# A change to a kernel

A Trainium2 kernel in Tile. Each change is traced through the code before it is run; then its result is given, and at the end why.

## The inputs

From the reference program:

~~~python
D_MODEL = 1024
BATCH = 1
SEQ = 256
DEPTH = 1
HEAD_DIM = 64
N_FOX_HEADS = 8
N_SB_HEADS = 8
FOX_WIDTH = N_FOX_HEADS * HEAD_DIM
SB_WIDTH = N_SB_HEADS * HEAD_DIM
LRU_WIDTH = D_MODEL
LRU_BLOCKS = 16
LRU_BLOCK_DIM = LRU_WIDTH // LRU_BLOCKS
CONV_WIDTH = 4
LRU_C = 8.0
N_BRANCHES = 3
N_EXPERTS = 32
TOP_K = 4
D_EXPERT = D_MODEL
SWIGLU_LIMIT = 7.0
SWIGLU_ALPHA = 1.702
Q_BLOCK = 128
EXPERT_BLOCK = 256
LN_EPS = 1e-5
DEEPNORM_ALPHA = (2.0 * DEPTH) ** 0.25
DEEPNORM_BETA = (8.0 * DEPTH) ** -0.25
IN_SIZES = (FOX_WIDTH, FOX_WIDTH, FOX_WIDTH, N_FOX_HEADS, SB_WIDTH, SB_WIDTH, SB_WIDTH, LRU_WIDTH, LRU_WIDTH)
IN_SPLITS = tuple(sum(IN_SIZES[:i + 1]) for i in range(len(IN_SIZES) - 1))
D_IN = sum(IN_SIZES)
kernel_name = 'hybrid_fox_stickbreak_rglru_moe_deepnorm'
~~~

The reference program's inputs, by name, type and shape:

~~~text
x: float32 [1, 256, 1024]
c: float32 [1, 1024]
w_ada: float32 [1, 1024, 6144]
b_ada: float32 [1, 6144]
ln1_g: float32 [1, 1024]
ln1_b: float32 [1, 1024]
w_in: float32 [1, 1024, 5128]
b_f: float32 [1, 8]
conv_w: float32 [1, 4, 1024]
conv_b: float32 [1, 1024]
lru_wa: float32 [1, 16, 64, 64]
lru_ba: float32 [1, 1024]
lru_wx: float32 [1, 16, 64, 64]
lru_bx: float32 [1, 1024]
lru_lambda: float32 [1, 1024]
w_gate: float32 [1, 1024, 3072]
b_gate: float32 [1, 3072]
w_pa: float32 [1, 512, 1024]
w_pb: float32 [1, 512, 1024]
w_pc: float32 [1, 1024, 1024]
w_o: float32 [1, 1024, 1024]
ln2_g: float32 [1, 1024]
ln2_b: float32 [1, 1024]
w_router: float32 [1, 1024, 32]
b_router: float32 [1, 32]
w_gu: float32 [1, 32, 1024, 2048]
b_gu: float32 [1, 32, 2048]
w_down: float32 [1, 32, 1024, 1024]
b_down: float32 [1, 32, 1024]
~~~

## The kernel

This version passes the check below. Parts that the changes do not touch are left out, as marked.

~~~python
from contextlib import ExitStack
import concourse.bass as bass
import concourse.tile as tile
from concourse import mybir
from concourse.bass import ds
from concourse._compat import with_exitstack
F32 = mybir.dt.float32
F32R = mybir.dt.float32r
I32 = mybir.dt.int32
U32 = mybir.dt.uint32
AF = mybir.ActivationFunctionType
OP = mybir.AluOpType
AX = mybir.AxisListType
PSUM = bass.MemoryType.PSUM
T = 256
D = 1024
NE = 32
CAP = 64
ALPHA = 2.0 ** 0.25
EPS = 1e-5
NEG = -1e30
BIG = 4096.0
RING = 5
GSLOT = 6
GROUP = 4
PAIR = 2
WB = 3
ADA = "00001" "1" "111000" "0000" "00" "1111" "0111" "01110111" "1111111111"
WFAT = 1
ROUND = (0, 2, 3, 1, 5, 7, 4, 6)
UNITS = ((0, 0), (1, 0), (0, 1), (1, 1), (0, 2), (0, 3), (1, 2), (1, 3))
HOME = {"low": (10, 11, 6, 1), "mid": (2, 3, 7, 8, 12, 4), "m1": (17, 18, 14, 15)}
PARTS = ((slice(0, 4),), (slice(0, 4),), (slice(0, 4),), (slice(0, 2), slice(2, 4)))
C_COND, C_S1, C_CW, C_CB, C_BA, C_BX, C_LAM, C_BG, C_BF, C_S2, C_L1 = 0, 8, 24, 56, 64, 72, 80, 88, 112, 113, 129
N_PCOL = 145
K_ID, K_ONE = 0, 128
K_SU, K_SL, K_MASK, K_I32, K_I64, K_II = 0, 128, 256, 512, 544, 608
N_CST, N_CST2 = 256, 672
@with_exitstack
def hybrid_layer_kernel(ctx: ExitStack, tc: tile.TileContext, a: dict, dbg=None):
    nc = tc.nc
    V, S, PE, POOL = nc.vector, nc.scalar, nc.tensor, nc.gpsimd
    def dump(name, ap):
        if dbg is not None and name in dbg:
            nc.sync.dma_start(dbg[name], ap)
    pers = ctx.enter_context(tc.tile_pool(name="pers", bufs=1))
    span = ctx.enter_context(tc.tile_pool(name="span", bufs=1))
    def banks(pool, sizes):
        return lambda tag, name: pool.tile([128, 512], F32, tag=tag, name=name, bufs=sizes[tag])
    def mm(out, lhsT, rhs, start, stop):
        PE.matmul(out, lhsT, rhs, start=start, stop=stop)
    last_load = [None]
    NOSYNC = mybir.DependencyInfo(mybir.DependencyClass.NoSync, mybir.DependencyReason.DATA)
    def after(i, j):
        tc.add_manual_dep(i.ins, j.ins.name, NOSYNC, reason="order")
        return i
    def load(src, name="raw"):
        r = ring.tile([128, 2048], F32, tag="raw", name=name)
        shape = src.shape
        v = r if len(shape) == 2 else r.rearrange("p (a b) -> p a b", a=shape[1])
        last_load[0] = nc.sync.dma_start(v, src)
        return r
    def load_later(out, src):
        after(nc.sync.dma_start(out, src), last_load[0])
    def halves(n, name):
        w = wp.tile([128, 4096], F32R, tag="w", name=name)
        return w[:, :n], w[:, n:2 * n]
    def split(raw, behind=()):
        wh, wl = halves(2048, "w")
        raws = raw if isinstance(raw, list) else [raw]
        w = 2048 // len(raws)
        for n, r in enumerate(raws):
            c = slice(n * w, (n + 1) * w)
            i = S.activation(wh[:, c], r, AF.Copy)
            j = V.tensor_tensor(wl[:, c], r, wh[:, c].bitcast(F32), op=OP.subtract)
            for ins, b in zip((i, j), behind):
                if b is not None:
                    after(ins, b)
        return wh, wl
    def split_to(hi, lo, src):
        return S.activation(hi, src, AF.Copy), V.tensor_tensor(lo, src, hi.bitcast(F32), op=OP.subtract)
    p1 = ExitStack()
    low = p1.enter_context(tc.tile_pool(name="low", bufs=1))
    ring = p1.enter_context(tc.tile_pool(name="ring", bufs=RING))
    mid = p1.enter_context(tc.tile_pool(name="mid", bufs=1))
    wp = p1.enter_context(tc.tile_pool(name="wp", bufs=WB))
    m1 = p1.enter_context(tc.tile_pool(name="m1", bufs=1))
    pools = {"low": low, "mid": mid, "m1": m1}
    home = {i: pools[n] for n, places in HOME.items() for i in places}
    ps1 = p1.enter_context(tc.tile_pool(name="ps1", bufs=1, space=PSUM))
    bank = banks(ps1, {"g": 2, "a": 2, "b": 2, "m": 2})
    def f4(i, name, dt=F32):
        return home.get(i, m1).tile([128, 1024], dt, tag=f"s{i}", name=name)
    def small(shape, name, dt=F32):
        return m1.tile(shape, dt, tag=name, name=name)
# ... lines 96 to 99 left out
    cst = pers.tile([128, N_CST], F32, name="cst")
# ... lines 101 to 103 left out
    cst2 = pers.tile([128, N_CST2 - K_I32], F32, name="cst2")
    ident = cst[:, K_ID:K_ID + 128]
    ones = cst[:, K_ONE:K_ONE + 128]
    SU, SL = tri[:, :128], tri[:, 128:]
    iota32, iota64, II = cst2[:, 0:32], cst2[:, 32:96], cst2[:, 96:160]
    xs = [span.tile([128, D], F32, tag=f"x{t}", name=f"x{t}") for t in range(2)]
# ... lines 110 to 112 left out
    br = pers.tile([128, NE], F32, name="br")
    def col(c, n=1):
        return pcol[:, c:c + n]
    cond = pers.tile([128, 8], F32, name="cond")
    V_t = pers.tile([128, 8], F32, name="cond_t")
# ... lines 118 to 122 left out
    def four(t):
        return t.rearrange("p (f t) -> p f t", f=4)
    def kt(*tiles):
        return lambda k: tiles[k // 4][:, k % 4, :]
    def ada_acc(vec, acc, halves=False):
        for j in range(4):
            raw = load(a["w_ada"][vec, j]).rearrange("p (k c) -> p k c", k=2)
            n = 2 if halves and j == 3 else 1
            for h in range(n):
                c = slice(h * D // n, (h + 1) * D // n)
                for i in range(2):
                    k = 2 * j + i
                    if k == 0:
                        V.tensor_scalar(acc[:, c], raw[:, i, c], cond[:, 0:1], None, op0=OP.mult)
                    else:
                        V.scalar_tensor_tensor(acc[:, c], raw[:, i, c], cond[:, k:k + 1], acc[:, c],
                                               op0=OP.mult, op1=OP.add)
            yield
    def col_sums(acc, p, h):
        mm(p, acc[:, h * 128:(h + 1) * 128], ones[:, 0:1], True, True)
# ... lines 143 to 155 left out
    sh1 = pers.tile([128, 16], F32, name="sh1")
    V.tensor_tensor(sh1[:, 0:8], pada[:, 0:8], col(C_S1, 8), op=OP.add)
    hh = span.tile([128, 8, T], F32R, tag="hh", name="hh")
    hl = span.tile([128, 8, T], F32R, tag="hl", name="hl")
    for b in range(4):
# ... lines 161 to 169 left out
        split_to(hh[:, k:k + 2, :], hl[:, k:k + 2, :], hf)
    hx = (lambda k: hh[:, k, :], lambda k: hl[:, k, :])
    dump("hf", hh.bitcast(F32))
    def bcast(slot, i, name):
        t = f4(slot, name)
        load_later(t, a["bvec"][i:i + 1, :].to_broadcast([128, D]))
        return t
    def ada_row(vec, out, bi, plus, slot, col_out=None):
# ... lines 178 to 180 left out
        for n in range(2):
            p = bank("m", "pa")
            c = slice(512 * n, 512 * n + 512)
            mm(p, ones, acc[:, c], True, True)
            V.scalar_tensor_tensor(out[:, c], p, plus, out[:, c], op0=OP.add, op1=OP.add)
        if col_out is not None:
            p = bank("m", "pac")
            for h in range(8):
# ... lines 189 to 192 left out
    s2c = pers.tile([128, 16], F32, name="s2c")
    def ada_rest():
        rows["g2p"] = span.tile([128, D], F32, tag="g2p", name="g2p")
        yield from ada_row(5, rows["g2p"], 3, 1.0, 0)
        rows["G2"] = f4(16, "G2")
        yield from ada_row(4, rows["G2"], 2, 1.0, GSLOT, s2c[:, 8:16])
        rows["B2"] = f4(0, "B2")
        yield from ada_row(3, rows["B2"], 1, 0.0, 1, s2c[:, 0:8])
        rows["g1p"] = f4(9, "g1p")
        yield from ada_row(2, rows["g1p"], 0, 1.0, 17)
        V.tensor_scalar(rows["g1p"], rows["g1p"], 0.5, None, op0=OP.mult)
        yield
    rest = ada_rest()
    ada_n = [0]
    def ada_step():
        ada_n[0] += 1
        if ADA[ada_n[0]] == "1":
            next(rest, None)
    def proj_T(w, x, nk, p, off):
        wh, wl = (t.rearrange("p (k c) -> p k c", k=nk) for t in w)
        n = 0
        for u, y in ((wh, x[0]), (wh, x[1]), (wl, x[0])):
            for k in range(nk):
                mm(p, u[:, k, off:off + 128], y(k), n == 0, n == 3 * nk - 1)
                n += 1
    def proj_pair(src):
        w = split(load(src))
        p = bank("g", "pp")
        for f in range(2):
            proj_T(w, hx, 8, p[:, f * T:(f + 1) * T], f * 128)
        return p
    def proj_tok(src):
        wh, wl = (t.rearrange("p (k c) -> p k c", k=8) for t in split(load(src)))
        p = bank("g", "pt")
        for t in range(2):
            n = 0
            for x, w in ((hh, wh), (hl, wh), (hh, wl)):
                for k in range(8):
                    mm(p[:, t * 256:(t + 1) * 256], x[:, k, t * 128:(t + 1) * 128], w[:, k, :],
                       n == 0, n == 23)
                    n += 1
        return p
# ... lines 235 to 251 left out
    cl = pers.tile([128, 8], F32, name="cl")
    cm = pers.tile([128, 8], F32, name="cm")
# ... lines 254 to 258 left out
    cp = pers.tile([128, 8], F32, name="cp")
    cn = pers.tile([128, 8], F32, name="cn")
    V.tensor_scalar(cp, cl, 4.0, None, op0=OP.mult)
    V.tensor_scalar(cn, cl, -4.0, None, op0=OP.mult)
    hb = pers.tile([128, 16], F32, name="hb")
    V.tensor_scalar(hb, col(C_BA, 16), 0.5, None, op0=OP.mult)
    hbg = pers.tile([128, 24], F32, name="hbg")
# ... lines 266 to 268 left out
    def fox(h, qa, ka):
        hs = slice(64 * (h % 2), 64 * (h % 2) + 64)
        ft = h // 2
        p = bank("a", "fs")
# ... lines 273 to 280 left out
        st = m1.tile([128, 8], F32, tag="st", name="st", bufs=4)
# ... lines 282 to 294 left out
    def attend(h, w, v, o):
        hs = slice(64 * (h % 2), 64 * (h % 2) + 64)
        c = slice(64 * h, 64 * h + 64)
        mm(o[hs, :T], v[:, 0, c], w[:, :256], True, False)
        mm(o[hs, 128:T], v[:, 1, c], w[:, 256:384], False, True)
    def forget():
        wfh, wfl = (w.rearrange("p (k c) -> p k c", k=8) for w in halves(1024, "wf"))
        rf = ring.tile([128, 8, 128], F32, tag="raw", name="rf")
# ... lines 303 to 319 left out
        FT = small([128, T], "FT")
        V.memset(fe, 1.0)
        V.tensor_tensor_scan(FT, fe, fy, 0.0, OP.mult, OP.add)
        FS = small([128, T], "FS", F32R)
# ... lines 324 to 327 left out
        Fq = pers.tile([128, 2, 8], F32, name="Fq")
# ... lines 329 to 331 left out
        negid = pers.tile([128, 8], F32R, name="negid")
# ... lines 333 to 348 left out
    def stick(h, qb, kb):
        hs = slice(64 * (h % 2), 64 * (h % 2) + 64)
        ft = h // 2
        p = bank("a", "bs")
        mm(p[:, :256], kb[hs, ft, :128], qb[hs, ft, :], True, True)
        mm(p[:, 256:384], kb[hs, ft, 128:], qb[hs, ft, 128:], True, True)
        n = slice(0, 384)
        l = da[:, h % 2, n]
        S.activation(l, p[:, n], AF.Abs)
# ... lines 358 to 407 left out
    for q in range(2):
        r, i, th = (f4(s, n) for s, n in zip(((7, 8, 9), (0, 1, 17))[q], ("r", "i", "th")))
        lru.append((r, i, th))
        for u in range(2):
            pr, pi = bank("a", "pr"), bank("b", "pi")
            for f in range(2):
                ft = 4 * q + 2 * u + f
                p, c = slice(f * T, f * T + T), slice((2 * u + f) * T, (2 * u + f) * T + T)
                mm(pr[:, p], wab[:, ft, :], xv[q][:, c], True, True)
                mm(pi[:, p], wxb[:, ft, :], xv[q][:, c], True, True)
# ... lines 418 to 422 left out
    for q, (r, i, th) in enumerate(lru):
# ... lines 424 to 427 left out
        for f in range(4):
            c = slice(f * T, f * T + T)
            V.tensor_tensor_scan(th[:, c], r[:, c], i[:, c], 0.0, OP.mult, OP.add)
    mg = [four(f4(2 + q, f"merged{q}")) for q in range(2)]
    def merged(f0):
        return mg[f0 // 4][:, f0 % 4:f0 % 4 + 2, :]
    def project(x, src, nk, i):
        nf = 16 // nk
        w = split(load(src[i]))
        for f2 in range(nf // 2):
            p = bank("g", "pm")
            for f in range(2):
                proj_T(w, x, nk, p[:, f * T:(f + 1) * T], (2 * f2 + f) * 128)
            yield i * nf + 2 * f2, p.rearrange("p (f t) -> p f t", f=2)
# ... lines 442 to 451 left out
    for q, (r, i, th) in enumerate(lru):
# ... lines 453 to 455 left out
        split_to(och, ocl, four(th))
        oc.append((och, ocl))
    dump("oc", oc[0][0].bitcast(F32))
    tgu = f4(18, "tgu").rearrange("p (b c) -> p b c", b=2)
    last_tanh = [None]
    def gate_pair(b, i, out):
        p = proj_pair(a["w_gate"][4 * b + i])
        for f in range(2):
            c = 8 * b + 2 * i + f
            last_tanh[0] = after(S.activation(out[:, f, :], p[:, f * T:(f + 1) * T], AF.Tanh, scale=0.5,
                                              bias=hbg[:, c:c + 1]), end_sqrt)
        ada_step()
    for i in range(4):
        t = tgu[:, i % 2].rearrange("p (f t) -> p f t", f=2)
        gate_pair(0, i, t)
        V.scalar_tensor_tensor(merged(2 * i), t, 1.0, merged(2 * i), op0=OP.add, op1=OP.mult)
    def add_branch(b, x, src, nk):
        for q in range(2):
            tg = four(f4(14 + q, "tg4"))
# ... lines 475 to 477 left out
            for i in range(q * nch, (q + 1) * nch):
                for f0, pv in project(x, src, nk, i):
                    u = tgu[:, (f0 // 2) % 2].rearrange("p (f t) -> p f t", f=2)
                    fq = f0 - 4 * q
# ... lines 482 to 496 left out
    gbc = pers.tile([128, 16], F32, name="gbc")
# ... lines 498 to 511 left out
    for b in range(4):
        f = slice(2 * (b % 2), 2 * (b % 2) + 2)
        split_to(mhl[b // 2][0][:, f, :], mhl[b // 2][1][:, f, :], merged(2 * b))
    mx_ = kt(mhl[0][0], mhl[1][0]), kt(mhl[0][1], mhl[1][1])
    stats = [small([128, 4, 6], f"stats{t}") for t in range(2)]
    lg = small([128, 2, NE], "lg")
    mx = pers.tile([128, 2, 8], F32, name="mx")
    ix = pers.tile([128, 2, 8], U32, name="ix")
    ixf = pers.tile([128, 2, 8], F32, name="ixf")
    gt = pers.tile([128, 2, 4], F32, name="gt")
    sm = pers.tile([128, 4], F32, name="sm")
    sel = pers.tile([128, 2, NE], F32, name="sel")
    gate = pers.tile([128, 2, NE], F32, name="gate")
    pos = pers.tile([128, 2, NE], F32, name="pos")
    h2h = span.tile([128, 2, D], F32R, tag="hh", name="h2h")
    h2l = span.tile([128, 2, D], F32R, tag="hl", name="h2l")
    def exp_ln(i):
        return after(S.preload_act_table_set("natural_log_exp_and_others"), i)
    def norm_cols(st, name, table):
        mv = pers.tile([128, 6], F32, name=name)
        V.bn_aggr(mv[:, 0:2], st)
        V.tensor_scalar(mv[:, 1:2], mv[:, 1:2], EPS, None, op0=OP.add)
        after(S.activation(mv[:, 2:3], mv[:, 1:2], AF.Ln), table)
        S.activation(mv[:, 3:4], mv[:, 2:3], AF.Exp, scale=-0.5)
        V.tensor_tensor(mv[:, 4:5], mv[:, 3:4], mv[:, 3:4], op=OP.mult)
        V.scalar_tensor_tensor(mv[:, 4:5], mv[:, 4:5], mv[:, 1:2], mv[:, 3:4], op0=OP.mult, op1=OP.mult)
        V.tensor_scalar(mv[:, 4:5], mv[:, 4:5], -0.5, None, op0=OP.mult)
        V.scalar_tensor_tensor(mv[:, 3:4], mv[:, 3:4], 1.5, mv[:, 4:5], op0=OP.mult, op1=OP.add)
        return mv
# ... lines 541 to 544 left out
    rT = [f4(14 + t, "rT").rearrange("p (k c) -> p k c", k=8) for t in range(2)]
    h2s = [f4((5, 13)[t], "h2") for t in range(2)]
    def unit(t, j):
        if j not in wo:
            wo[j] = [w.rearrange("p (k c) -> p k c", k=8) for w in split(load(a["w_o"][j]))]
        p = bank("g", "py")
        n = 0
        for x, w in ((mx_[0], wo[j][0]), (mx_[1], wo[j][0]), (mx_[0], wo[j][1])):
            for k in range(8):
                mm(p[:, :256], x(k)[:, t * 128:(t + 1) * 128], w[:, k, :], n == 0, n == 23)
                n += 1
        c = slice(256 * j, 256 * j + 256)
        u = small([128, 256], "uo")
        V.tensor_tensor(u, p[:, :256], g1p[:, c], op=OP.mult)
# ... lines 559 to 565 left out
    def route(t):
# ... lines 567 to 576 left out
        oh = m1.tile([128, 4, NE], F32, tag=f"oh{t}", name="oh")
# ... lines 578 to 586 left out
        for n in range(2):
            c = slice(512 * n, 512 * n + 512)
            V.scalar_tensor_tensor(h2s[t][:, c], xs[t][:, c], mv[:, 0:1], G2[:, c], op0=OP.subtract, op1=OP.mult)
        for n in range(2):
            c = slice(512 * n, 512 * n + 512)
            V.scalar_tensor_tensor(h2s[t][:, c], h2s[t][:, c], mv[:, 3:4], B2[:, c], op0=OP.mult, op1=OP.add)
            split_to(h2h[:, t, c], h2l[:, t, c], h2s[t][:, c])
        V.tensor_scalar(sm[:, t:t + 1], mx[:, t, 0:1], -1.0, None, op0=OP.mult)
        ends[:] = [S.activation(gt[:, t, :], mx[:, t, 0:4], AF.Exp, bias=sm[:, t:t + 1], accum_out=sm[:, 2 + t:3 + t])]
        V.reciprocal(sm[:, t:t + 1], sm[:, 2 + t:3 + t])
        V.tensor_scalar(gt[:, t, :], gt[:, t, :], sm[:, t:t + 1], None, op0=OP.mult)
        V.tensor_tensor(oh, oh, gt[:, t, :, None].to_broadcast([128, 4, NE]), op=OP.mult)
        V.tensor_reduce(gate[:, t, :], oh.rearrange("p j e -> p e j"), axis=AX.X, op=OP.add)
    for t, j in UNITS:
        unit(t, j)
        if j == 3:
            route(t)
    dump("gate", gate)
    dump("pos", pos)
    p1.close()
    m2 = ctx.enter_context(tc.tile_pool(name="m2", bufs=1, reuse_waits="tile"))
    ps2 = ctx.enter_context(tc.tile_pool(name="ps2", bufs=1, space=PSUM, reuse_waits="tile"))
    bank = banks(ps2, {"g": 4, "y": 2, "m": 2})
    def flat(tag, name):
        return m2.tile([128, 512], F32, tag=tag, name=name, bufs={"gs": 2, "y": 3}[tag])
    def big(n, name):
        return m2.tile([128, 4 * D], F32, tag=f"b{n}", name=name)
    for n in range(8):
        big(n, "place")
    m2.tile([128, 2, GROUP, CAP], F32R, tag="P", name="place", bufs=2)
    chunk = [0]
    def place_of(name):
        chunk[0] += 1
        return big(ROUND[(chunk[0] - 1) % len(ROUND)], name)
    def load_chunk(src):
        r = place_of("raw")
        nc.sync.dma_start(r, src.rearrange("p r c -> p (r c)"))
        return r
    def gu_chunk(e, q):
        return load_chunk(a["w_gu"][e, q])
    def down_chunk(e, j):
        return load_chunk(a["w_down"][e, j])
    def pair_tile(name):
        return m2.tile([128, 8, 2, CAP], F32, tag="xg", name=name, bufs=3)
    pair_tile("place")
    ahead = {(0, q): gu_chunk(0, q) for q in range(4)}
    bge = m2.tile([128, NE, 16], F32, name="bge")
    g2c = m2.tile([128, 512], F32, name="g2c")
    rows4 = m2.tile([128, D], F32, name="rows4")
    ahead.update({(1, q): gu_chunk(1, q) for q in range(4)})
    nc.sync.dma_start(bge, a["b_gu_f"])
    for i in range(4):
        nc.sync.dma_start(rows4[32 * i:32 * i + 1, :], a["bvec"][4 + i:5 + i, :])
    acc = xs
    def spread(i, n):
        p = bank("m", "prow")
        mm(p, ones[32 * i:32 * i + 1, :], rows4[32 * i:32 * i + 1, n * 512:(n + 1) * 512], True, True)
        return p
    xg = {}
    def columns_on_halves():
        for n in range(2):
            V.tensor_copy(g2c[64 * n:64 * n + 64, :], g2p[64 * n:64 * n + 64, 512 * n:512 * n + 512])
            yield
    def gather(g):
        es = range(g * GROUP, (g + 1) * GROUP)
        P = m2.tile([128, 2, GROUP, CAP], F32R, tag="P", name="P", bufs=2)
        for t in range(2):
            V.tensor_tensor(P[:, t], iota64[:, None, :].to_broadcast([128, GROUP, CAP]),
                            pos[:, t, es[0]:es[0] + GROUP, None].to_broadcast([128, GROUP, CAP]), op=OP.is_equal)
            yield
        pairs = [pair_tile("xg") for _ in range(GROUP // 2)]
        for i, e in enumerate(es):
            xg[e] = (pairs[i // 2], P, i)
        n = GROUP * CAP
        for k in range(8):
            p = bank("m", "pgx")
            c = slice(k * 128, (k + 1) * 128)
            for i, src in enumerate((h2h, h2l)):
                for t in range(2):
                    mm(p[:, :n], src[:, t, c], P[:, t].rearrange("p e s -> p (e s)"), i == t == 0, i == t == 1)
            for i, x in enumerate(pairs):
                S.activation(x[:, k].rearrange("p e s -> p (e s)"), p[:, i * 2 * CAP:(i + 1) * 2 * CAP], AF.Copy)
            yield
    Gs = {}
    def place(e):
        _, P, i = xg[e]
        pgt = m2.tile([128, 2, 2, CAP], F32, tag="pgt", name="pgt", bufs=1)
        for t in range(2):
            V.tensor_scalar(pgt[:, t], P[:, t, i, None, :].bitcast(F32).to_broadcast([128, 2, CAP]),
                            gate[:, t, e:e + 1], None, op0=OP.mult)
        p = bank("m", "pG")
        for t in range(2):
            PE.transpose(p[:, t * 128:(t + 1) * 128], pgt[:, t].rearrange("p h s -> p (h s)"), ident)
        G = m2.tile([128, T], F32, tag="G", name="G", bufs=3)
        S.activation(G, p[:, :T], AF.Copy)
        Gs[e] = G
        yield
    def lo_hi(n):
        return slice(64 * n, 64 * n + 64)
    def up(e, gu, k):
        x, _, i = xg[e]
        if k % 2 == 0 and (e, k // 2) not in ahead:
            ahead[e, k // 2] = gu_chunk(e, k // 2)
        w = ahead[e, k // 2]
        for n in range(2):
            for h in range(2):
                c = (k % 2) * 2 * D + h * D + n * 512
                mm(gu[n][lo_hi(h), :], x[:, k, i % 2, :], w[:, c:c + 512], k == 0, k == 7)
    def evacuate(gu):
        gs = [flat("gs", "gs") for _ in range(2)]
        for n in range(2):
            S.activation(gs[n], gu[n], AF.Copy)
        return gs
    acts = {}
    def swiglu(e, gs):
        act = m2.tile([128, 8, CAP], F32, tag="act", name="act", bufs=2)
        for n in range(2):
            p = bank("m", "pT")
            for f in range(4):
                PE.transpose(p[:, f * 128:(f + 1) * 128], gs[n][:, f * 128:(f + 1) * 128], ident)
            yield
            pv = p.rearrange("p (f i s) -> p i f s", f=4, i=2)
            t = m2.tile([128, 2, 4, CAP], F32, tag="t", name="t", bufs=1)
            for i in range(2):
                b = bge[:, e, 8 * i + 4 * n:8 * i + 4 * n + 4]
                V.tensor_tensor(t[:, i], pv[:, i], b[:, :, None].to_broadcast([128, 4, CAP]), op=OP.add)
            V.tensor_scalar(t[:, 0], t[:, 0], 7.0, None, op0=OP.min)
            sg = m2.tile([128, 4, CAP], F32, tag="sg", name="sg", bufs=2)
            S.activation(sg, t[:, 0], AF.Sigmoid, scale=1.702)
            yield
            V.tensor_scalar(t[:, 1], t[:, 1], 7.0, -7.0, op0=OP.min, op1=OP.max)
            V.scalar_tensor_tensor(t[:, 1], t[:, 1], 1.0, t[:, 0], op0=OP.add, op1=OP.mult)
            yield
            V.tensor_tensor(act[:, 4 * n:4 * n + 4, :], sg, t[:, 1], op=OP.mult)
            acts[e] = act
            yield
    def down(e, f, yp):
        if f % 4 == 0:
            ahead[e, "d"] = down_chunk(e, f // 4)
        w = ahead[e, "d"]
        for n in range(2):
            c = (f % 4) * D + n * 512
            mm(yp[lo_hi(n), :], acts[e][:, f, :], w[:, c:c + 512], f == 0, f == 7)
    def down_out(yp):
        y = flat("y", "y")
        V.tensor_tensor(y, yp, g2c, op=OP.mult)
        return y
    def load_last():
        e, raw = NE - 1, []
        for n in range(2):
            r = place_of("rawl").rearrange("p (f c) -> p f c", f=8)
            for j in range(2):
                for q in PARTS[2 * n + j]:
                    nc.sync.dma_start(r[:, 4 * j + q.start:4 * j + q.stop, :],
                                      a["w_down"][e, j, :, q, n * 512:(n + 1) * 512])
            raw.append(r)
        return raw
    def down_last(pend, raw):
        e = NE - 1
        yp = [bank("m", f"yp{n}") for n in range(2)]
        p = [[bank("g", f"pC{t}") for t in range(2)] for n in range(2)]
        for n in range(2):
            for i, (G, z) in enumerate(pend):
                for t in range(2):
                    mm(p[n][t], G[lo_hi(n), t * 128:(t + 1) * 128], z[lo_hi(n), :], i == 0, False)
        for n in range(2):
            c = slice(n * 512, (n + 1) * 512)
            for f in range(8):
                mm(yp[n][lo_hi(f % 2), :], acts[e][:, f, :], raw[n][:, f, :], f < 2, f > 5)
            y = flat("y", "yl")
            V.tensor_tensor(y, yp[n], g2p[:, c], op=OP.mult)
            for t in range(2):
                mm(p[n][t], Gs[e][:, t * 128:(t + 1) * 128], y, False, True)
            for t in range(2):
                V.tensor_tensor(acc[t][:, c], acc[t][:, c], p[n][t], op=OP.add)
    def combine(pend):
        for t in range(2):
            p = [bank("m", f"pC{n}") for n in range(2)]
            for i, (G, y) in enumerate(pend):
                for n in range(2):
                    mm(p[n], G[lo_hi(n), t * 128:(t + 1) * 128], y[lo_hi(n), :], i == 0, i == len(pend) - 1)
            yield
            for n in range(2):
                c = slice(n * 512, (n + 1) * 512)
                V.tensor_tensor(acc[t][:, c], acc[t][:, c], p[n], op=OP.add)
            yield
    ovf = {}
    def start_moe():
        for n in range(2):
            c = slice(n * 512, (n + 1) * 512)
            for i, (m, op0, op1) in enumerate(((0, OP.subtract, OP.mult), (3, OP.mult, OP.add))):
                p = spread(i, n)
                for t in range(2):
                    V.scalar_tensor_tensor(acc[t][:, c], acc[t][:, c], mvs[t][:, m:m + 1], p, op0=op0, op1=op1)
                yield
        gTs = m2.tile([NE, T], F32, tag="sg", name="gTs", bufs=2)
# ... lines 783 to 787 left out
        for n in range(2):
            c = slice(n * 512, (n + 1) * 512)
            bd = flat("y", "bd")[:NE]
            S.dma_start(bd, a["b_down"][:, c])
# ... lines 792 to 801 left out
        ov = pers.tile([128, NE], F32, name="ov")
        V.tensor_scalar(ov, pn[:, :NE], CAP + 0.5, None, op0=OP.is_gt)
        rk = pers.tile([128, NE], F32, name="rk")
        V.tensor_tensor_scan(rk, ones[:, :NE], ov, 0.0, OP.mult, OP.add)
        n_ov = pers.tile([128, 1], I32, name="n_ov")
# ... lines 807 to 809 left out
        ol = m2.tile([128, 16, NE], F32, tag="P", name="ol", bufs=2)
        lst = pers.tile([128, 16], F32, name="lst")
        lsi = pers.tile([128, 16], I32, name="lsi")
# ... lines 813 to 820 left out
        go = pers.tile([128, 2, NE], F32, name="go")
        V.tensor_scalar(go, pos, CAP - 0.5, None, op0=OP.is_gt)
        V.tensor_tensor(go, go, gate, op=OP.mult)
        ovf.update(n=n_ov, lst=lst, lsi=lsi, go=go)
        yield
    l2 = []
    def second_rows():
        for i in (2, 3):
            row = pair_tile(f"l2{i}").rearrange("p k e s -> p (k e s)")
            for n in range(2):
                S.activation(row[:, n * 512:(n + 1) * 512], spread(i, n), AF.Copy)
                yield
            l2.append(row)
    side = []
    def step(n):
        while n and side:
            if next(side[0], "end") == "end":
                side.pop(0)
            else:
                n -= 1
    def finish():
        step(10 ** 6)
# ... lines 843 to 845 left out
    for e in range(NE + 1):
# ... lines 847 to 854 left out
        gs = evacuate(gu)
        side.append(swiglu(e, gs))
        side.append(place(e))
        if e == 0:
            side.append(columns_on_halves())
            side.append(start_moe())
            continue
        if e % GROUP == GROUP - 2 and e + 2 < NE:
            side.append(gather(e // GROUP + 1))
        if e == NE - 1:
            side.append(second_rows())
            finish()
        yp = bank("y", "yp")
        for f in range(8):
            down(e - 1, f, yp)
            if f % 2:
                step(3)
        if e == NE - 1:
            raw_last = load_last()
        y = down_out(yp)
        pend.append((Gs[e - 1], y))
        if e < NE - 1 and len(pend) == PAIR:
            side.append(combine(pend))
            pend = []
    l2g, l2b = l2
    st2 = pers.tile([128, 2, 2, 6], F32, name="st2")
    mv2 = pers.tile([128, 2, 6], F32, name="mv2")
    zs = big(0, "zs")[:, :2 * D].rearrange("p (t c) -> p t c", t=2)
    zs = [zs[:, t] for t in range(2)]
    def normalize():
# ... lines 885 to 890 left out
        V.tensor_scalar(var, var, EPS, None, op0=OP.add)
        S.activation(root, var, AF.Sqrt)
        V.reciprocal(inv, root)
        V.tensor_tensor(tmp, inv, inv, op=OP.mult)
        V.tensor_tensor(tmp, tmp, var, op=OP.mult)
        V.tensor_scalar(tmp, tmp, -0.5, 1.5, op0=OP.mult, op1=OP.add)
        V.tensor_tensor(inv, inv, tmp, op=OP.mult)
        for t in range(2):
            for n in range(2):
                c = slice(n * 512, (n + 1) * 512)
                V.scalar_tensor_tensor(zs[t][:, c], acc[t][:, c], mv2[:, t, 0:1], l2g[:, c],
                                       op0=OP.subtract, op1=OP.mult)
    normalize()
    n_over = nc.values_load(ovf["n"][0:1, 0:1], min_val=0, max_val=15)
    with tc.For_i(0, n_over) as it:
        e = nc.values_load(ovf["lsi"][0:1, ds(it, 1)], engines=[mybir.EngineType.SP], min_val=0, max_val=NE - 1)
        gsel = m2.tile([128, 2, NE], F32, name="gsel")
        gcol = m2.tile([128, 2], F32, name="gcol")
        ecol = m2.tile([128, 1], F32, name="ecol")
        V.tensor_copy(ecol, ovf["lst"][:, ds(it, 1)])
        for t in range(2):
            V.scalar_tensor_tensor(gsel[:, t, :], iota32, ecol, ovf["go"][:, t, :], op0=OP.is_equal, op1=OP.mult,
                                   accum_out=gcol[:, t:t + 1])
        be = m2.tile([128, 16], F32, name="be")
        nc.sync.dma_start(be, a["b_gu_e"][ds(e, 1)].rearrange("o p f -> (o p) f"))
        hx = big(1, "h2Tf")[:, :2 * D].rearrange("p (k t) -> p k t", k=8)
        for t in range(2):
            h2 = big(2, "h2f")[:, :D]
            V.tensor_tensor(h2, h2h[:, t, :].bitcast(F32), h2l[:, t, :].bitcast(F32), op=OP.add)
            for b in range(2):
                p = bank("m", "phf")
                for k in range(4):
                    PE.transpose(p[:, k * 128:(k + 1) * 128], h2[:, (4 * b + k) * 128:(4 * b + k + 1) * 128], ident)
                S.activation(hx[:, 4 * b:4 * b + 4, t * 128:(t + 1) * 128],
                             p.rearrange("p (k c) -> p k c", k=4), AF.Copy)
        aT = big(3, "aT")[:, :2 * D].rearrange("p (f t) -> p f t", f=8)
        for c in range(4):
            pgu = []
            for i in range(2):
                rv = big(4 + i, "rawf")[:, :2 * D].rearrange("p (k c) -> p k c", k=8)
                for q in range(4):
                    nc.sync.dma_start(rv[:, 2 * q:2 * q + 2, :],
                                      a["w_gu"][ds(e, 1), q, :, :, i * 1024 + c * 256:i * 1024 + c * 256 + 256]
                                      .rearrange("o p r c -> (o p) r c"))
                p = bank("g", "pfg")
                for f in range(2):
                    for k in range(8):
                        mm(p[:, f * T:(f + 1) * T], rv[:, k, f * 128:(f + 1) * 128], hx[:, k, :], k == 0, k == 7)
                pgu.append(p)
            for f in range(2):
                gus = m2.tile([128, 2, T], F32, tag="t", name="fgu", bufs=1)
                g, u = gus[:, 0], gus[:, 1]
                s = m2.tile([128, T], F32, tag="sg", name="fsg", bufs=2)
                ft = 2 * c + f
                V.tensor_scalar(g, pgu[0][:, f * T:(f + 1) * T], be[:, ft:ft + 1], 7.0, op0=OP.add, op1=OP.min)
                V.tensor_scalar(u, pgu[1][:, f * T:(f + 1) * T], be[:, 8 + ft:9 + ft], 7.0, op0=OP.add, op1=OP.min)
                V.tensor_scalar(u, u, -7.0, 1.0, op0=OP.max, op1=OP.add)
                S.activation(s, g, AF.Sigmoid, scale=1.702)
                V.tensor_tensor(g, g, s, op=OP.mult)
                V.tensor_tensor(aT[:, ft, :], g, u, op=OP.mult)
        py = [[bank("g", f"py{t}{n}") for n in range(2)] for t in range(2)]
        for j in range(4):
            rv = big(6 + j % 2, "rawd")[:, :2 * D].rearrange("p (r c) -> p r c", r=2)
            nc.sync.dma_start(rv, a["w_down"][ds(e, 1), j // 2, :, 2 * (j % 2):2 * (j % 2) + 2, :]
                              .rearrange("o p r c -> (o p) r c"))
            for rr in range(2):
                f = 2 * j + rr
                for t in range(2):
                    for n in range(2):
                        mm(py[t][n], aT[:, f, t * 128:(t + 1) * 128],
                           rv[:, rr, n * 512:(n + 1) * 512], f == 0, f == 7)
        for t in range(2):
            for n in range(2):
                c = slice(n * 512, (n + 1) * 512)
                u = flat("gs", "uf")
                V.scalar_tensor_tensor(u, py[t][n], gcol[:, t:t + 1], g2p[:, c], op0=OP.mult, op1=OP.mult)
                V.tensor_tensor(acc[t][:, c], acc[t][:, c], u, op=OP.add)
        normalize()
    dump("acc", acc[0])
    for t in range(2):
        for n in range(2):
            c = slice(n * 512, (n + 1) * 512)
            V.scalar_tensor_tensor(zs[t][:, c], zs[t][:, c], mv2[:, t, 3:4], l2b[:, c], op0=OP.mult, op1=OP.add)
            nc.sync.dma_start(a["out"][t * 128:(t + 1) * 128, c], zs[t][:, c])
def layout(inputs):
    import numpy as np
    g = {k: np.asarray(v) for k, v in inputs.items()}
    f = np.float32
    def blocks(w, cols):
        k, c = w.shape
        return np.ascontiguousarray(w.reshape(k // 128, 128, c // cols, cols).transpose(2, 1, 0, 3)
                                    .reshape(c // cols, 128, (k // 128) * cols))
    def cols(v):
        return v.reshape(-1, 128).T
    def block_diag(w):
        o = np.zeros((128, 8, 128), w.dtype)
        v = w.reshape(8, 2, 64, 64)
        for i in range(2):
            o[64 * i:64 * i + 64, :, 64 * i:64 * i + 64] = v[:, i].transpose(1, 0, 2)
        return o.reshape(128, 1024)
    w_in = g["w_in"][0]
    b_ada = g["b_ada"][0].reshape(6, D)
    pcol = np.zeros((128, N_PCOL), f)
    pcol[:, C_COND:C_COND + 8] = cols(g["c"][0])
    pcol[:, C_S1:C_S1 + 16] = cols(b_ada[0:2])
# ... lines 996 to 1002 left out
    pcol[:, C_L1 + 8:C_L1 + 16] = cols(g["ln1_b"][0])
    wf = np.zeros((D, 128), w_in.dtype)
    for r in (0, 32, 64, 96):
        pcol[r:r + 8, C_BF] = g["b_f"][0]
        wf[:, r:r + 8] = w_in[:, 1536:1544]
    i = np.arange(128)
    cst = np.zeros((128, N_CST), f)
    cst[:, K_ID:K_ID + 128] = np.eye(128)
    cst[:, K_ONE:K_ONE + 128] = 1.0
    cst2 = np.zeros((128, N_CST2), f)
    cst2[:, K_SU:K_SU + 128] = i[:, None] < i[None, :]
    cst2[:, K_SL:K_SL + 128] = i[:, None] > i[None, :]
    cst2[:, K_MASK + 128:K_MASK + 256] = np.where(i[None, :] <= i[:, None], 0.0, NEG)
    cst2[:, K_I32:K_I32 + 32] = np.arange(32)
    cst2[:, K_I64:K_I64 + 64] = np.arange(64)
    cst2[:, K_II:K_II + 64] = np.concatenate([np.eye(64), np.eye(64)])
    return {
        "x": np.ascontiguousarray(g["x"][0]),
        "pcol": pcol,
        "cst": cst,
        "cst2": cst2,
        "wf": blocks(wf, 128)[0],
        "w_router": np.ascontiguousarray(g["w_router"][0].reshape(8, 128, NE).transpose(1, 0, 2)).reshape(128, 256),
        "b_router": np.ascontiguousarray(g["b_router"]),
        "bvec": np.ascontiguousarray(np.concatenate(
            [b_ada[2:6], g["ln1_g"], g["ln1_b"], g["ln2_g"], g["ln2_b"]])),
        "w_ada": np.ascontiguousarray(g["w_ada"][0].reshape(4, 2, 128, 6, D).transpose(3, 0, 2, 1, 4)
                                      .reshape(6, 4, 128, 2 * D)),
        "w_in": blocks(np.concatenate([w_in[:, :1536], w_in[:, 1544:]], axis=1), 256),
        "wab": block_diag(g["lru_wa"][0]),
        "wxb": block_diag(g["lru_wx"][0]),
        "w_gate": blocks(g["w_gate"][0], 256),
        "w_pa": blocks(g["w_pa"][0], 512),
        "w_pb": blocks(g["w_pb"][0], 512),
        "w_pc": blocks(g["w_pc"][0], 256),
        "w_o": blocks(g["w_o"][0], 256),
        "b_gu_f": np.ascontiguousarray(g["b_gu"][0].reshape(NE, 16, 128).transpose(2, 0, 1)),
        "b_gu_e": np.ascontiguousarray(g["b_gu"][0].reshape(NE, 16, 128).transpose(0, 2, 1)),
        "w_gu": np.ascontiguousarray(g["w_gu"][0].reshape(NE, 4, 2, 128, 2 * D).transpose(0, 1, 3, 2, 4)),
        "w_down": np.ascontiguousarray(g["w_down"][0].reshape(NE, 2, 4, 128, D).transpose(0, 1, 3, 2, 4)),
        "b_down": np.ascontiguousarray(g["b_down"][0]),
    }
def kernel(**inputs):
    import numpy as np
    import concourse.bacc as bacc
    from concourse.bass_utils import run_bass_kernel_spmd
    nc = bacc.Bacc("TRN2", target_bir_lowering=False, num_devices=1)
    arrays, args = {}, {}
    for name, v in layout(inputs).items():
        arrays[f"in_{name}_dram"] = v
        args[name] = nc.dram_tensor(f"in_{name}_dram", v.shape, mybir.dt.from_np(v.dtype), kind="ExternalInput").ap()
    args["out"] = nc.dram_tensor("out_0_dram", (T, D), F32, kind="ExternalOutput").ap()
    with tile.TileContext(nc, schedule_with_timeline_sim=True) as tc:
        hybrid_layer_kernel(tc, args)
    r = run_bass_kernel_spmd(nc, [arrays], core_ids=[0])
    return r.results[0]["out_0_dram"].reshape(1, T, D)
~~~

## The check

Each version is built for the chip and then run in the instruction-level simulator with its race detector on. The run must end, and the outputs must be finite and agree with the reference within bounds. A version can fail by a data race, a semaphore race, a deadlock, NaN or inf, wrong values, a read of memory that it has not written, or a refusal by the build. The simulator fills memory that was never written with NaN and refuses most reads of bytes that still belong to an earlier tile. Tile gives a tile its slot at its first write; tiles of one tag take their slots in the order in which the code first writes them, while other ready work may be reordered; a deadlock over slots is found when the kernel is built.

## Change 1, to the kernel above

~~~diff
--- before.py
+++ after.py
@@ -27,10 +27,10 @@
 WB = 3
 ADA = "00001" "1" "111000" "0000" "00" "1111" "0111" "01110111" "1111111111"
 WFAT = 1
-ROUND = (0, 2, 3, 1, 5, 7, 4, 6)
+PLACES = 4
 UNITS = ((0, 0), (1, 0), (0, 1), (1, 1), (0, 2), (0, 3), (1, 2), (1, 3))
-HOME = {"low": (10, 11, 6, 1), "mid": (2, 3, 7, 8, 12, 4), "m1": (17, 18, 14, 15)}
-PARTS = ((slice(0, 4),), (slice(0, 4),), (slice(0, 4),), (slice(0, 2), slice(2, 4)))
+HOME = {"low": (10, 11, 6, 1, 17, 18, 2, 3), "mid": (7, 8, 12, 4), "m1": (14, 15)}
+PARTS = ((slice(0, 4), slice(4, 8)), (slice(0, 4), slice(4, 6), slice(6, 8)))
 C_COND, C_S1, C_CW, C_CB, C_BA, C_BX, C_LAM, C_BG, C_BF, C_S2, C_L1 = 0, 8, 24, 56, 64, 72, 80, 88, 112, 113, 129
 N_PCOL = 145
 K_ID, K_ONE = 0, 128
@@ -610,30 +610,30 @@
     def flat(tag, name):
         return m2.tile([128, 512], F32, tag=tag, name=name, bufs={"gs": 2, "y": 3}[tag])
     def big(n, name):
-        return m2.tile([128, 4 * D], F32, tag=f"b{n}", name=name)
-    for n in range(8):
+        return m2.tile([128, 8 * D], F32, tag=f"b{n}", name=name)
+    for n in range(PLACES):
         big(n, "place")
     m2.tile([128, 2, GROUP, CAP], F32R, tag="P", name="place", bufs=2)
     chunk = [0]
     def place_of(name):
         chunk[0] += 1
-        return big(ROUND[(chunk[0] - 1) % len(ROUND)], name)
+        return big((chunk[0] - 1) % PLACES, name)
     def load_chunk(src):
         r = place_of("raw")
-        nc.sync.dma_start(r, src.rearrange("p r c -> p (r c)"))
+        nc.sync.dma_start(r, src)
         return r
     def gu_chunk(e, q):
         return load_chunk(a["w_gu"][e, q])
-    def down_chunk(e, j):
-        return load_chunk(a["w_down"][e, j])
+    def down_chunk(e):
+        return load_chunk(a["w_down"][e])
     def pair_tile(name):
         return m2.tile([128, 8, 2, CAP], F32, tag="xg", name=name, bufs=3)
     pair_tile("place")
-    ahead = {(0, q): gu_chunk(0, q) for q in range(4)}
+    ahead = {(0, q): gu_chunk(0, q) for q in range(2)}
     bge = m2.tile([128, NE, 16], F32, name="bge")
     g2c = m2.tile([128, 512], F32, name="g2c")
     rows4 = m2.tile([128, D], F32, name="rows4")
-    ahead.update({(1, q): gu_chunk(1, q) for q in range(4)})
+    ahead.update({(1, q): gu_chunk(1, q) for q in range(2)})
     nc.sync.dma_start(bge, a["b_gu_f"])
     for i in range(4):
         nc.sync.dma_start(rows4[32 * i:32 * i + 1, :], a["bvec"][4 + i:5 + i, :])
@@ -685,12 +685,12 @@
         return slice(64 * n, 64 * n + 64)
     def up(e, gu, k):
         x, _, i = xg[e]
-        if k % 2 == 0 and (e, k // 2) not in ahead:
-            ahead[e, k // 2] = gu_chunk(e, k // 2)
-        w = ahead[e, k // 2]
+        if k % 4 == 0 and (e, k // 4) not in ahead:
+            ahead[e, k // 4] = gu_chunk(e, k // 4)
+        w = ahead[e, k // 4]
         for n in range(2):
             for h in range(2):
-                c = (k % 2) * 2 * D + h * D + n * 512
+                c = (k % 4) * 2 * D + h * D + n * 512
                 mm(gu[n][lo_hi(h), :], x[:, k, i % 2, :], w[:, c:c + 512], k == 0, k == 7)
     def evacuate(gu):
         gs = [flat("gs", "gs") for _ in range(2)]
@@ -721,25 +721,23 @@
             acts[e] = act
             yield
     def down(e, f, yp):
-        if f % 4 == 0:
-            ahead[e, "d"] = down_chunk(e, f // 4)
+        if f == 0:
+            ahead[e, "d"] = down_chunk(e)
         w = ahead[e, "d"]
         for n in range(2):
-            c = (f % 4) * D + n * 512
+            c = f * D + n * 512
             mm(yp[lo_hi(n), :], acts[e][:, f, :], w[:, c:c + 512], f == 0, f == 7)
     def down_out(yp):
         y = flat("y", "y")
         V.tensor_tensor(y, yp, g2c, op=OP.mult)
         return y
     def load_last():
-        e, raw = NE - 1, []
-        for n in range(2):
-            r = place_of("rawl").rearrange("p (f c) -> p f c", f=8)
-            for j in range(2):
-                for q in PARTS[2 * n + j]:
-                    nc.sync.dma_start(r[:, 4 * j + q.start:4 * j + q.stop, :],
-                                      a["w_down"][e, j, :, q, n * 512:(n + 1) * 512])
-            raw.append(r)
+        e = NE - 1
+        raw = place_of("rawl").rearrange("p (n f c) -> p n f c", n=2, f=8)
+        for n in range(2):
+            for q in PARTS[n]:
+                nc.sync.dma_start(raw[:, n, q, :],
+                                  a["w_down"][e].rearrange("p (f c) -> p f c", f=8)[:, q, n * 512:(n + 1) * 512])
         return raw
     def down_last(pend, raw):
         e = NE - 1
@@ -752,7 +750,7 @@
         for n in range(2):
             c = slice(n * 512, (n + 1) * 512)
             for f in range(8):
-                mm(yp[n][lo_hi(f % 2), :], acts[e][:, f, :], raw[n][:, f, :], f < 2, f > 5)
+                mm(yp[n][lo_hi(f % 2), :], acts[e][:, f, :], raw[:, n, f, :], f < 2, f > 5)
             y = flat("y", "yl")
             V.tensor_tensor(y, yp[n], g2p[:, c], op=OP.mult)
             for t in range(2):
@@ -913,9 +911,10 @@
                                    accum_out=gcol[:, t:t + 1])
         be = m2.tile([128, 16], F32, name="be")
         nc.sync.dma_start(be, a["b_gu_e"][ds(e, 1)].rearrange("o p f -> (o p) f"))
-        hx = big(1, "h2Tf")[:, :2 * D].rearrange("p (k t) -> p k t", k=8)
-        for t in range(2):
-            h2 = big(2, "h2f")[:, :D]
+        work = big(1, "work")
+        hx, aT = (work[:, i * 2 * D:(i + 1) * 2 * D].rearrange("p (k t) -> p k t", k=8) for i in range(2))
+        for t in range(2):
+            h2 = work[:, (4 + t) * D:(5 + t) * D]
             V.tensor_tensor(h2, h2h[:, t, :].bitcast(F32), h2l[:, t, :].bitcast(F32), op=OP.add)
             for b in range(2):
                 p = bank("m", "phf")
@@ -923,15 +922,14 @@
                     PE.transpose(p[:, k * 128:(k + 1) * 128], h2[:, (4 * b + k) * 128:(4 * b + k + 1) * 128], ident)
                 S.activation(hx[:, 4 * b:4 * b + 4, t * 128:(t + 1) * 128],
                              p.rearrange("p (k c) -> p k c", k=4), AF.Copy)
-        aT = big(3, "aT")[:, :2 * D].rearrange("p (f t) -> p f t", f=8)
         for c in range(4):
             pgu = []
             for i in range(2):
-                rv = big(4 + i, "rawf")[:, :2 * D].rearrange("p (k c) -> p k c", k=8)
+                rv = big(2 + i, "rawf")[:, :2 * D].rearrange("p (k c) -> p k c", k=8)
                 for q in range(4):
                     nc.sync.dma_start(rv[:, 2 * q:2 * q + 2, :],
-                                      a["w_gu"][ds(e, 1), q, :, :, i * 1024 + c * 256:i * 1024 + c * 256 + 256]
-                                      .rearrange("o p r c -> (o p) r c"))
+                                      a["w_gu"][ds(e, 1), q // 2, :, :].rearrange("o p (r c) -> (o p) r c", r=4)
+                                      [:, 2 * (q % 2):2 * (q % 2) + 2, i * 1024 + c * 256:i * 1024 + c * 256 + 256])
                 p = bank("g", "pfg")
                 for f in range(2):
                     for k in range(8):
@@ -950,9 +948,8 @@
                 V.tensor_tensor(aT[:, ft, :], g, u, op=OP.mult)
         py = [[bank("g", f"py{t}{n}") for n in range(2)] for t in range(2)]
         for j in range(4):
-            rv = big(6 + j % 2, "rawd")[:, :2 * D].rearrange("p (r c) -> p r c", r=2)
-            nc.sync.dma_start(rv, a["w_down"][ds(e, 1), j // 2, :, 2 * (j % 2):2 * (j % 2) + 2, :]
-                              .rearrange("o p r c -> (o p) r c"))
+            rv = big(2 + j % 2, "rawd")[:, :2 * D].rearrange("p (r c) -> p r c", r=2)
+            nc.sync.dma_start(rv, a["w_down"][ds(e, 1)].rearrange("o p (r c) -> (o p) r c", r=8)[:, 2 * j:2 * j + 2, :])
             for rr in range(2):
                 f = 2 * j + rr
                 for t in range(2):
@@ -1038,8 +1035,10 @@
         "w_o": blocks(g["w_o"][0], 256),
         "b_gu_f": np.ascontiguousarray(g["b_gu"][0].reshape(NE, 16, 128).transpose(2, 0, 1)),
         "b_gu_e": np.ascontiguousarray(g["b_gu"][0].reshape(NE, 16, 128).transpose(0, 2, 1)),
-        "w_gu": np.ascontiguousarray(g["w_gu"][0].reshape(NE, 4, 2, 128, 2 * D).transpose(0, 1, 3, 2, 4)),
-        "w_down": np.ascontiguousarray(g["w_down"][0].reshape(NE, 2, 4, 128, D).transpose(0, 1, 3, 2, 4)),
+        "w_gu": np.ascontiguousarray(g["w_gu"][0].reshape(NE, 2, 4, 128, 2 * D).transpose(0, 1, 3, 2, 4)
+                                      .reshape(NE, 2, 128, 8 * D)),
+        "w_down": np.ascontiguousarray(g["w_down"][0].reshape(NE, 8, 128, D).transpose(0, 2, 1, 3)
+                                        .reshape(NE, 128, 8 * D)),
         "b_down": np.ascontiguousarray(g["b_down"][0]),
     }
 def kernel(**inputs):
~~~

### Trace

**Step 1. Hunks in order.**
- Constants: `ROUND` goes, `PLACES = 4` comes. `HOME` moves slots 17, 18, 2, 3 into `low`. `PARTS` is regrouped into two entries.
- `big`: width 4·D becomes 8·D, tags b0..b7 become b0..b3, and `place_of` cycles modulo 4.
- `load_chunk`, `gu_chunk`, `down_chunk`, `ahead`: two chunks per expert for gate/up, one for down.
- `up`, `down`: new column arithmetic.
- `load_last`, `down_last`: one tile `[p, n, f, c]` in place of two.
- Overflow loop: `work` (b1) holds hx, aT and h2. `rawf` and `rawd` use b2/b3. The DRAM views are new.
- `layout`: `w_gu` becomes (NE, 2, 128, 8D), `w_down` becomes (NE, 128, 8D).

**Step 2. Space.** Before, eight tags of 4096·4 = 16 KiB make 128 KiB. After, four tags of 8192·4 = 32 KiB make 128 KiB. The set in `HOME` is {10,11,6,1,2,3,7,8,12,4,17,18,14,15} before and after. Each slot is 4 KiB, and all the pools involved are open together inside `p1`, so only addresses move. Growth is zero.

**Step 3. Does the move of slots 2, 3, 17, 18 break a lifetime?** `f4` looks up `home.get(i, m1)`, so every use of one number goes to one pool and one tag, and aliasing between names of the same slot is unchanged. Among what changes is what lies under b0. `low` now holds eight 4 KiB slots, among them merged0/1 (2, 3), tgu (18) and the slot-17 tiles. The first write of b0, `gu_chunk(0, 0)`, must wait for their readers. The printed readers, among them the `split_to(mhl...)` over `merged(2 * b)` and `add_branch`, all precede `p1.close()` in the code. None of them depends on an expert weight load, so the wait has no way back to itself. Later users of old data include `xs`, `g2p`, h2h/h2l (all `span`) and `mvs` (`pers`, through `norm_cols`), none of which are in `p1`. The load starts later or earlier, and no cycle forms. The hidden parts of `add_branch` and `unit` are unchanged and come before the close.

**Step 4. Layout against `up`.** `w_gu` row index is q·512 + r·128 + p after `reshape(NE, 2, 4, 128, 2 * D).transpose(0, 1, 3, 2, 4)`. Per partition there are 4 blocks of 2048. For k = 0: chunk 0, c = 0. For k = 3, h = 1, n = 1: c = 6144 + 1024 + 512 = 7680, ending at 8192, the tile edge. For k = 4: chunk 1, c = 0, rows 512 to 639, matching `x[:, 4]`. For k = 7 the row block is 896. All agree.

**Step 5. Layout against `down`.** `reshape(NE, 8, 128, D).transpose(0, 2, 1, 3)` gives block f at f·D. With f = 7, n = 1 the slice is 7680:8192. The reference to `ahead[e, "d"]` is set at f == 0 and kept through f = 7. Correct.

**Step 6. The DMA shape.** `r` is [128, 8192] and `src` is [128, 8192] for both `a["w_gu"][e, q]` and `a["w_down"][e]`. A row is 32 KiB contiguous, under the 64 KiB at which the Trainium skill describes rows being cut up. Descriptors are a few per engine, far below 65,535, and the 128-partition outer dimension gives 16 engines.

**Step 7. Rotation by hand.** Chunks 1 to 4: (0,0) b0, (0,1) b1, (1,0) b2, (1,1) b3. At e = 1, down(0) is chunk 5 in b0, whose holder was consumed by up(0). At e = 2: (2,0) b1, (2,1) b2, down(1) b3; earlier holders (0,1), (1,0), (1,1) are all consumed. At e = 3: (3,0) in b0 follows down(0), finished at e = 1; (3,1) takes b1 after (2,0); down(2) takes b2 after (2,1). At e = 30 the count reaches 5 + 29·3 = 92. At e = 31: (31,0) chunk 93 in b0, (31,1) b1, down(30) b2, `load_last` chunk 96 in b3. The old b3 holder is chunk 92, down(29), consumed at e = 30. Could a chunk need a slot whose reader comes later in the code? Every chunk n is fully read before chunk n + 4 is first written, given that the hidden loop head calls `up` for this e. No slot cycle.

**Step 8. `load_last`.** raw is [128, 2, 8, 512], 8192 elements. n = 0 loads f 0:4 and 4:8; n = 1 loads 0:4, 4:6, 6:8. Is any f unwritten? All sixteen blocks are covered. Source `[:, q, n*512:(n+1)*512]` has shape [128, |q|, 512], equal to the destination. `down_last` reads `raw[:, n, f, :]`, 512 contiguous fp32, and the start/stop flags are untouched.

**Step 9. Tail.** `zs` takes b0 after (31,0). The overflow loop's scratch from `big` uses b1, b2, b3 only, so the slot of `zs`, live across the loop, is undisturbed. `raw_last` in b3 is read in `down_last`, before `rawf` with i = 1; the tag makes the write wait.

**Step 10. `work`.** hx is 0:2048, aT 2048:4096, h2 at 4096:5120 for t = 0 and 5120:6144 for t = 1. They are disjoint and inside 8192. Splitting by k = 8 gives 256 = T. `aT[:, ft, :]` is written for ft = 0..7 before the down matmuls read it. hx is filled for both t before its first matmul. All are fp32 operands in SBUF, legal for TensorE as before.

**Step 11. Dynamic DRAM views.** `a["w_gu"][ds(e, 1), q // 2, :, :]` is [1, 128, 8192]; split r = 4, c = 2048. q = 0: r 0:2 of chunk 0, k 0,1. q = 3: chunk 1, r 2:4, k 6,7, into `rv[:, 6:8]`. The last column slice is 1024 + 768 to 2048. The down view: j = 3 takes r 6:8, giving f = 6, 7. The merged `o` has size 1. A static slice after the rearrange adds only a constant to the dynamic offset. `rawd` j = 0 in b2 waits for the last `rawf` matmuls; j = 2 waits for j = 0's.

**Step 12. Leftover names.** No printed line still uses `ROUND`, a second argument to `down_chunk`, or b4..b7. Hidden regions are stated unchanged and are not judged.

**Step 13. Weighing.** No fault was found. The riskiest new access is the b0 load over the late-read merged slots in `low`. It is closed by `p1.close()` following all their readers, with `reuse_waits="tile"` ordering the first write after them. Next is the four-place rotation, closed by `big((chunk[0] - 1) % PLACES, name)` with each holder consumed before its fourth successor. The forecast is a pass.

Verdict before the run: it passes the check (chance of passing: 90 in 100).

### Result

The version passed the check. It also gave the right result on a Trainium2 chip.

## Why change 1 passed

A near version deadlocked:

~~~text
DeadlockException: Deadlock detected!
Tile rawf_7747 (needed by I-7748, InstDMACopy from kernel.py::931) is waiting for a slot of tag 'b0' of pool 'm2' (bufs=1); all of that tag's slots are held by zs_7635.
Tile fgu_7777 (needed by I-7779, InstTensorScalarPtr from kernel.py::944) is waiting for a slot of tag 't' of pool 'm2' (bufs=1); all of that tag's slots are held by fgu_7769.
If the tiles on a line above must be live at the same time, raise bufs= for their tag or give some of them another tag.
  line 1055, in kernel: with tile.TileContext(nc, schedule_with_timeline_sim=True) as tc:
~~~

From that version to this one:

~~~diff
--- before.py
+++ after.py
@@ -912,9 +912,8 @@
         be = m2.tile([128, 16], F32, name="be")
         nc.sync.dma_start(be, a["b_gu_e"][ds(e, 1)].rearrange("o p f -> (o p) f"))
-        hx = big(1, "h2Tf")[:, :2 * D].rearrange("p (k t) -> p k t", k=8)
-        aTh = big(2, "aTh")
-        aT = aTh[:, :2 * D].rearrange("p (f t) -> p f t", f=8)
-        for t in range(2):
-            h2 = aTh[:, (2 + t) * D:(3 + t) * D]
+        work = big(1, "work")
+        hx, aT = (work[:, i * 2 * D:(i + 1) * 2 * D].rearrange("p (k t) -> p k t", k=8) for i in range(2))
+        for t in range(2):
+            h2 = work[:, (4 + t) * D:(5 + t) * D]
             V.tensor_tensor(h2, h2h[:, t, :].bitcast(F32), h2l[:, t, :].bitcast(F32), op=OP.add)
             for b in range(2):
@@ -927,5 +926,5 @@
             pgu = []
             for i in range(2):
-                rv = big((3, 0)[i], "rawf")[:, :2 * D].rearrange("p (k c) -> p k c", k=8)
+                rv = big(2 + i, "rawf")[:, :2 * D].rearrange("p (k c) -> p k c", k=8)
                 for q in range(4):
                     nc.sync.dma_start(rv[:, 2 * q:2 * q + 2, :],
@@ -950,5 +949,5 @@
         py = [[bank("g", f"py{t}{n}") for n in range(2)] for t in range(2)]
         for j in range(4):
-            rv = big((3, 0)[j % 2], "rawd")[:, :2 * D].rearrange("p (r c) -> p r c", r=2)
+            rv = big(2 + j % 2, "rawd")[:, :2 * D].rearrange("p (r c) -> p r c", r=2)
             nc.sync.dma_start(rv, a["w_down"][ds(e, 1)].rearrange("o p (r c) -> (o p) r c", r=8)[:, 2 * j:2 * j + 2, :])
             for rr in range(2):
~~~

The overflow loop is the easiest place to break, because `zs = big(0, "zs")` is still live across it. `normalize()` writes zs before and inside the loop, and the final `V.scalar_tensor_tensor(zs[t][:, c], ...)` and its DMA read it afterwards. Four tags with one slot each leave only b1, b2 and b3 for loop scratch.

`work = big(1, "work")` packs hx (0:2048), aT (2048:4096) and h2 (4096:6144) into one 8192-element tile. That frees b2, so `big(2 + i, "rawf")` and `big(2 + j % 2, "rawd")` never ask for b0.

The near version put aT and h2 in b2 and used `big((3, 0)[i], "rawf")`. The message shows rawf_7747 waiting for b0, held by zs_7635. zs can be released only after its last accessor, which comes after that load in the code. The second line likely follows from the first: fgu_7769 needs `pgu[1]`, whose weights are the blocked rawf, so fgu_7777 cannot take tag 't'. The deciding rule is slot release after all accessors at bufs=1, shown by the message and the code.

`big((3, 0)[j % 2], "rawd")` would ask for b0 in the same way; that was not run separately.

The trace in hindsight. The forecast was right. Step 9 decided it: zs in b0, loop scratch in b1, b2 and b3. The recount of step 7 holds (92 after e = 30, then 93 to 96 in b0, b1, b2, b3), as do the offsets in steps 4, 5, 8 and 10. Step 3 rests on a guess about addresses when it puts the `low` slots under b0, and on left-out readers. Step 7 rests on the left-out loop head. The pass settles both doubts as far as the build and simulator go, and the chip gave the right result. Step 13 ranked the b0 load as riskiest and did not name zs, though the near version broke on zs.

To carry over. When a change merges one-slot tags into fewer, larger ones, list every tile still read after a loop and check that no scratch tile inside the loop asks for its tag.
